# A change to a kernel

A Trainium2 kernel in raw Bass. Each change is traced through the code before it is run; then its result is given, and at the end why.

## The inputs

From the reference program:

~~~python
D_MODEL = 1024
BATCH = 1
SEQ = 512
DEPTH = 1
N_META = 16
EPS = 1e-6
DA_HEADS = 4
DA_HEAD_DIM = 64
DA_V_DIM = 2 * DA_HEAD_DIM
DA_WIDTH = DA_HEADS * DA_V_DIM
ROPE_THETA = 500000.0
ROPE_DIM = DA_HEAD_DIM // 4
Q_BLOCK = 128
GLA_HEADS = 4
GLA_DK = 64
GLA_DV = 128
GLA_WIDTH = GLA_HEADS * GLA_DV
GLA_GATE_RANK = 16
GLA_TAU = 16.0
GLA_CHUNK = 64
MIX_WIDTH = DA_WIDTH + GLA_WIDTH
IN_SIZES = (DA_HEADS * 2 * DA_HEAD_DIM, DA_HEADS * 2 * DA_HEAD_DIM, DA_WIDTH, GLA_HEADS * GLA_DK, GLA_HEADS * GLA_DK, GLA_WIDTH, GLA_WIDTH, GLA_GATE_RANK, GLA_GATE_RANK)
IN_WIDTH = sum(IN_SIZES)
PEER_HEADS = 8
PEER_NKEYS = 128
PEER_EXPERTS = PEER_NKEYS * PEER_NKEYS
PEER_KEY_DIM = 128
PEER_TOPK = 16
PEER_BLOCK = 256
POOL_WINDOWS = (2, 4, 8, 16)
POOL_GROUPS = len(POOL_WINDOWS)
POOL_WIDTH = D_MODEL
POOL_GROUP = POOL_WIDTH // POOL_GROUPS
SGU_CHUNK = 128
SGU_WIDTH = D_MODEL
SGU_HEADS = 8
SGU_HEAD_DIM = SGU_WIDTH // SGU_HEADS
N_BRANCHES = 2
D_FF = 2816
CONV_WIDTH = 3
def setup_inputs(seed=0):
    out = dict(first_inputs(seed))
    for name, value in second_inputs(seed + 1).items():
        if name != "x":
            out[name + "_2"] = value
    return out
def setup_inputs(seed=0):
    import zlib
    import numpy as np
    out = dict(_drawn_inputs(seed))
    spreads = {}
    factors = {'da_subln_w': 9.078,
     'gla_gate_b_f': 2.71,
     'gla_gate_b_b': 2.886,
     'gla_norm_w': 12.014,
     'final_norm_w': 7.257,
     'pool_scale_2': 8.485,
     'sgu_norm_2': 30.489,
     'b_spatial_2': 10.177,
     'conv_b_2': 4.41,
     'ple_norm_2': 200.0,
     'ln2_w': 12.604,
     'ffn_norm_2': 3.987}
    for name, (base, spread) in spreads.items():
        noise = np.random.default_rng([zlib.crc32(name.encode()), seed]).standard_normal(out[name].shape)
        drawn = base * np.exp(spread * noise) if base else spread * noise
        out[name] = jnp.asarray(drawn.astype(out[name].dtype))
    for name, factor in factors.items():
        out[name] = (out[name] * factor).astype(out[name].dtype)
    return out
~~~

## The kernel

This version passes the check below. Parts that the changes do not touch are left out, as marked.

~~~python
from contextlib import ExitStack
import concourse.bass as bass
import numpy as np
from concourse import mybir
P = 128
D = 1024
KC = D // P
T = 512
TT = T // P
M = 16
TM = T + M
HEADS = 4
DH = 64
# ... lines 14 to 26 left out
GS = 16.0
ISW = 1.0 / WS
# ... lines 29 to 48 left out
for _name, _n in (("ln1", 8), ("ln2", 8), ("final1", 8), ("mixn", 8), ("pscale", 8), ("sgun", 8), ("ffnn", 8),
                  ("plen", 8), ("final2", 8), ("convw", 6 * FC), ("convb", 2 * FC), ("subln", 1), ("glan", 1),
# ... lines 51 to 53 left out
NVEC = _at
# ... lines 55 to 91 left out
def build(nc, io, out):
# ... lines 93 to 95 left out
    with ctx:
        def sem(name):
            return ctx.enter_context(nc.semaphore(name))
        WORDS = 53200
        arena = ctx.enter_context(nc.sbuf_tensor("arena", [P, WORDS], f32))
        psum = ctx.enter_context(nc.psum_tensor("psum", [P, 8 * 512], f32))
        class Region:
            def __init__(self, start):
                self.at = self.top = start
            def take(self, n, dt=f32):
# ... lines 106 to 109 left out
                return v if dt is f32 else v.bitcast(dt)
        def v3(ap, a):
            return ap.rearrange("p (a b) -> p a b", a=a)
        def bank(b, n=512, off=0):
            return psum[:, b * 512 + off:b * 512 + off + n]
# ... lines 115 to 127 left out
        vec = base.take(NVEC)
# ... lines 129 to 140 left out
        X = v3(base.take(KC * TM), KC)
# ... lines 142 to 173 left out
        E = v3(Region(x_parts + HEADS * TM // 2).take(2 * T), 2)
        r = Region(first_end)
        E = [E[:, 0, :], E[:, 1, :], r.take(T)]
# ... lines 177 to 212 left out
        own_tok = psum[:, 6 * 512:8 * 512]
# ... lines 214 to 265 left out
        prw = v3(r.take(2 * T), 2)
# ... lines 267 to 269 left out
        pgs = v3(r.take(KC * T), KC)
        yout = v3(r.take(KC * T), KC)
# ... lines 272 to 304 left out
        inv_done, spread_done = sem("inv_done"), sem("spread_done")
        xn_done, xh_done, xl_done = sem("xn_done"), sem("xh_done"), sem("xl_done")
        squares_added = sem("squares_added")
        NORMS = ("ln1", "ln2", "mixn", "ffnn", "plen", "final2")
        ADDED = {"ln1": (3, 7), "ln2": (0, 5), "ffnn": (0, 5), "final2": (0, 5)}
        def roots_table(i):
            nc.scalar.activation(small[:, 48 + i:49 + i], EPSC, ACT.Sqrt)
        class Norm:
            def __init__(self, name, b, sums=None):
                self.i = NORMS.index(name)
                self.b, self.sums = b, b if sums is None else sums
                self.w, self.meta, self.double = VEC[name], name == "ln1", name == "mixn"
                self.cut = name != "final2"
                self.cols = TM if self.meta else T
                self.tiles = TT + 1 if self.meta else TT
                self.n = 2 * TT if self.double else self.tiles
                self.lo, self.hi = ADDED.get(name, (KC, KC))
                self.before = sum(ADDED[x][1] - ADDED[x][0] for x in NORMS[:self.i] if x in ADDED)
                self.sq = nsq1 if self.meta else nsq
                self.squares = xsq if self.double else self.sq
                self.std = (nstd1 if self.meta else nstd)[:, 0:self.n]
                self.inv = (ninv1 if self.meta else ninv)[:, 0:self.n]
# ... lines 327 to 333 stand in the diff
                    act.wait_ge(std_done, self.i + 1)
                    nc.scalar.activation(self.inv, self.std, ACT.Sqrt).then_inc(inv_done, 1)
                else:
                    act.wait_ge(ss_done, self.i + 1)
                    nc.scalar.activation(self.std, bank(self.sums, self.n), ACT.Sqrt, bias=EPSC,
                                         scale=1.0 / D).then_inc(std_done, 1)
                meanwhile()
                if self.cut:
                    for c in range(KC):
                        act.wait_ge(xn_done, self.i * KC + c + 1)
                        nc.scalar.activation(xh[:, c, 0:self.cols], self.sq[:, c, 0:self.cols],
                                             ACT.Copy).then_inc(xh_done, 1)
            def sum(self, pe, c):
                first = c == 0
# ... lines 348 to 361 left out
                    last.then_inc(ss_done, 1)
            def add_squares(self, eng, op):
                for c in range(self.lo + 1, self.hi + 1):
                    eng.wait_ge(sq_act, self.i * KC + c + 1)
                    if c > self.lo + 1:
                        eng.wait_ge(squares_added, self.before + c - self.lo - 1)
                    op.tensor_tensor(self.sq[:, self.lo, 0:self.cols], self.sq[:, self.lo, 0:self.cols],
                                     self.sq[:, c, 0:self.cols], ALU.add).then_inc(squares_added, 1)
            def spread(self, pe):
                pe.wait_ge(inv_done, self.i + 1)
                for at, b in ((TT, self.b), (0, self.b - 1)) if self.double else ((0, self.b),):
                    for t in range(self.tiles):
                        rows = P if t < TT else M
                        last = nc.tensor.matmul(psum[:, b * 512 + t * P:b * 512 + t * P + rows],
# ... lines 376 to 382 stand in the diff
                    dchain.link(nc.vector.tensor_scalar(moments[:, 0:TT], s1, EPS, None, ALU.add))
                    dchain.link(nc.vector.scalar_tensor_tensor(out=moments[:, TT:2 * TT], in0=moments[:, 0:TT], scalar=EPS,
                                                               in1=s2, op0=ALU.mult, op1=ALU.add))
                    nc.vector.reciprocal(self.std, moments).then_inc(std_done, 1)
                else:
                    dve.wait_ge(std_done, self.i + 1)
# ... lines 389 to 396 stand in the diff
                        nc.vector.scalar_tensor_tensor(
# ... lines 398 to 404 stand in the diff
            def wait_cut(self, pe, c=KC - 1):
                pe.wait_ge(xl_done, self.i * KC + c + 1)
        EPSC = small[:, 0:1]
        NLAM = small[:, 1:2]
        SUBW = small[:, 2:3]
        LAMP = small[:, 4:6]
        LAME = small[:, 6:8]
        nmx = small[:, 8:12]
        zs = small[:, 12:16]
        rzs = small[:, 16:24]
        vss = small[:, 24:32]
        vrs = small[:, 32:40]
        PSC = small[:, 56:64]
        one = ones[:, 0:1]
# ... lines 419 to 421 left out
        def cut_high(act, g, s):
            act.wait_ge(slab_in[s], g * 16 + 16)
            wait(act, slab_done, g * SLOTS + (s + 1 - SLOTS))
            nc.scalar.activation(wh[:, s, :], wraw[:, s, :], ACT.Copy, scale=WS).then_inc(high_cut, 1)
        def cut_high_scaled(act, g, s):
            act.wait_ge(slab_in[s], g * 16 + 16)
            wait(act, slab_done, g * SLOTS + (s + 1 - SLOTS))
            nc.scalar.activation(wh[:, s, :], wraw[:, s, :], ACT.Copy, scale=WS).then_inc(slab_read, 1)
            act.wait_ge(slab_read, g * SLOTS + (s + 1 - LOW_POOL))
            nc.scalar.activation(wraw[:, s, :], wraw[:, s, :], ACT.Copy, scale=WS).then_inc(high_cut, 1)
# ... lines 432 to 438 left out
        class Cuts:
            def __init__(self, eng, cut):
                self.eng, self.cut, self.n = eng, cut, 0
            def upto(self, n):
                while self.n <= min(n, N_END - 1):
                    self.cut(self.eng, self.n // SLOTS, slot(self.n))
                    self.n += 1
            def ahead(self, g, s):
                s += SLOTS - 1
                self.cut(self.eng, g + s // SLOTS, s % SLOTS)
# ... lines 449 to 465 left out
        def chunk(pe, n, sl, ps, sh=None, slo=None, kc=KC, meta=None, norm=None, half=None, cols=T):
            sh = xh if sh is None else sh
            slo = xl if slo is None else slo
            pe.wait_ge(low_cut, n + 1)
            for c in range(kc) if half is None else range(half * kc // 2, (half + 1) * kc // 2):
                if norm is not None:
# ... lines 472 to 474 left out
                if meta is not None:
                    last = parts(meta, *a, sh[:, c, T:TM], slo[:, c, T:TM], c == 0, c == kc - 1)
# ... lines 477 to 522 left out
        act_in = [sem(f"act_in{i}") for i in range(GRP)]
        g_stored, g_in = [sem(f"g_stored{i}") for i in range(2)], [sem(f"g_in{i}") for i in range(2)]
        gelu_out, gated_out, a_cut, expert_done, acc_out = (sem("gelu_out"), sem("gated_out"), sem("a_cut"),
                                                       sem("expert_done"), sem("acc_out"))
        own_turned, own_acted = sem("own_turned"), sem("own_acted")
        own_in = [sem(f"own_in{i}") for i in range(ROWS)]
        own_dotted, own_added = sem("own_dotted"), sem("own_added")
        a_high = sem("a_high")
        final1_out = sem("final1_out")
        pads, small_in = sem("pads"), sem("small_in")
        psc_out, window_out, y_out_, y_high = sem("psc_out"), sem("window_out"), sem("y_out_"), sem("y_high")
        WIN_STEPS = [sum((KC - 1 - i) // 2 + 1 for i in range(p)) for p in range(KC + 1)]
        zpool_out, pool_cut, y_cut = sem("zpool_out"), sem("pool_cut"), sem("y_cut")
        v_out, vsq_out, v_normed = sem("v_out"), sem("vsq_out"), sem("v_normed")
# ... lines 537 to 545 stand in the diff
        def pairs(x, odd):
            at = T if odd else P
            return A_at[x].rearrange("p (a b) -> p a b", a=2)[:, :, at:at + P]
        def expo(n, rows=P):
            b = 6 + n % 2 if n >= 2 else 1 + 2 * n
            return psum[0:rows, b * 512:(b + 1) * 512]
        def need_level_free(eng, h, li):
            if li <= NS:
                eng.wait_ge(lev_done, (h - 1) * len(UNITS) + UNITS.index(li) + 1)
            else:
                eng.wait_ge(wide_done, h)
        def opposite(first, second, s, side):
            n = T // (2 * s)
            gap = second.offset - first.offset + (s if side == 0 else -s)
# ... lines 560 to 562 left out
        def _(sp):
            sp.dma_start(X[:, :, T:TM], io["metaT"]).then_inc(meta_in, 16)
            for i in range(XL):
                c = slice(i * KC // XL, (i + 1) * KC // XL)
                sp.dma_start(X[:, c, 0:T], io["xT"][:, c, :]).then_inc(x_in[i], 16)
                if i == 0:
                    sp.dma_start(pick, io["pick"]).then_inc(picks_in, 16)
                    sp.dma_start(ident, io["ident"]).then_inc(picks_in, 16)
            sp.dma_start(vec, io["vec"]).then_inc(vecs_in, 16)
            for s in range(SLOTS):
                sp.dma_start(wraw[:, s, :], io["w"][s]).then_inc(slab_in[s], 16)
            for dst, name in ((ones, "ones"), (iota, "iota"), (perm, "perm"), (masks, "masks"), (ropec, "ropec"),
                              (ropes, "ropes"), (icnt, "icnt"), (io16, "io16"), (w2[0:DH], "w2"), (wz, "wz"),
                              (steps, "steps"), (strip8, "strip8")):
                sp.dma_start(dst, io[name]).then_inc(consts_in, 16)
            def slabs(lo, hi):
                with sp.Fori(lo // SLOTS, hi // SLOTS) as g:
                    for s in range(SLOTS):
                        sp.wait_ge(low_cut, g * SLOTS + (s + 1 - SLOTS))
                        sp.dma_start(wraw[:, s, :], io["w"][bass.ds(g * SLOTS + s, 1)].rearrange(
                            "a p n -> p (a n)")).then_inc(slab_in[s], 16)
            slabs(SLOTS, N_WO)
            for s in range(SLOTS):
                sp.wait_ge(lev_done, (HEADS - 1) * len(UNITS) + 1 + max(UNITS.index(2 * s), UNITS.index(2 * s + 1)))
                sp.dma_start(wraw[:, s, :], io["w"][N_WO + s]).then_inc(slab_in[s], 16)
            slabs(N_WO + SLOTS, N_PQ + SLOTS)
            sp.wait_ge(res_out, KC)
            sp.dma_start(keysT, io["keysT"]).then_inc(keys_in, 16)
            slabs(N_PQ + SLOTS, N_U + TAIL_AT // SLOTS * SLOTS + 2 * SLOTS)
            sp.wait_ge(g_done, GT * OCT * 2)
            for s in range(SLOTS):
                n = N_U + TAIL_AT // SLOTS * SLOTS + 2 * SLOTS + s
                sp.wait_ge(low_cut, n + 1 - SLOTS)
                sp.dma_start(wraw[:, s, :], io["w"][n]).then_inc(slab_in[s], 16)
            for s in range(GRP):
                sp.dma_start(vraw[:, s, :], io["v"][NK - GRP + s]).then_inc(vslab_in[s], 16)
            sp.wait_ge(g_stored[0], (GD + 1) // 2 * 16)
            sp.wait_ge(g_stored[1], GD // 2 * 16)
            def load_group(g, par, first=False):
                wait(sp, gated_out, (g - 1) * GRP)
                at = NK - GRP if first else (g - 1) * GRP
                sp.dma_start(GB[par], gmat[:, :, bass.ds(at * NT, GRP * NT)].rearrange(
# ... lines 605 to 607 left out
                for s in range(GRP):
                    sp.wait_ge(vlow_cut, g * GRP + (s + 1 - GRP))
                    sp.dma_start(vraw[:, s, :], io["v"][bass.ds(at + s, 1)].rearrange(
                        "a p n -> p (a n)")).then_inc(vslab_in[s], 16)
                    if not isinstance(g, int) or g > 1:
                        sp.wait_ge(gated_out, g * GRP + (s + 1 - GRP))
                    sp.wait_ge(act_stored[s], (g - 1) * 16 + 16)
                    sp.dma_start(act_s[:, s, :], early[bass.ds(at + s, 1)].rearrange(
                        "a p n -> p (a n)")).then_inc(act_in[s], 16)
            load_group(0, 0, first=True)
            load_group(1, 1)
            with sp.Fori(0, GROUPS // 2 - 2) as o:
                load_group(o * 2 + 2, 0)
                load_group(o * 2 + 3, 1)
            load_group(GROUPS - 2, 0)
            slabs(N_POOL, N_POOL + SLOTS)
            load_group(GROUPS - 1, 1)
            sp.wait_ge(acc_out, KC)
            sp.dma_start(wsT, io["wsT"]).then_inc(small_in, 16)
# ... lines 627 to 636 stand in the diff
        def _(pe):
            pe.wait_ge(picks_in, 32)
            n1 = Norm("ln1", 6)
            for c in range(KC):
                n1.sum(pe, c)
            pe.wait_ge(lam_step, 1)
            nc.tensor.matmul(bank(2, 2), pick[0:DH, TT:TT + 1].to_broadcast([DH, P]), LAMP[0:DH, :], start=True,
                             stop=True).then_inc(lam_step, 1)
            n1.spread(pe)
            def rope_swap(n):
                if n == 0:
                    pe.wait_ge(consts_in, 192)
                pe.wait_ge(rope_in, n + 1)
                src = q[:, n, :] if n < HEADS else k[:, n - HEADS, 0:T]
# ... lines 651 to 656 left out
            for n in range(N_Q, N_V):
# ... lines 658 to 661 left out
                elif n > N_Q + 1:
                    if n == N_Q + 2:
                        pe.wait_ge(lam_step, 3)
                    chunk(pe, n, slot(n), bank(n % 4), meta=bank(4 + n % 2, M) if n >= N_K else None)
# ... lines 666 to 668 left out
            for part in range(2):
# ... lines 670 to 673 left out
                for g in range(4):
                    n = N_V + 4 * part + g
                    pe.wait_ge(low_cut, n + 1)
                    for c in range(2):
                        w_h, w_l = wslab(slot(n), c, 512)
                        for t in range(5):
# ... lines 680 to 683 left out
                            last = parts(psum[0:P if t < TT else M, b * 512:(b + 1) * 512],
# ... lines 685 to 689 left out
            for c in range(KC):
                a = wzh[:, c, :], wzl[:, c, :]
                parts(psum[0:DH, 2 * 512:3 * 512], *a, xh[:, c, 0:T], xl[:, c, 0:T], c == 0, c == KC - 1)
                last = parts(psum[0:DH, 3 * 512:3 * 512 + M], *a, xh[:, c, T:TM], xl[:, c, T:TM], c == 0,
# ... lines 694 to 696 left out
            for n in range(N_GQ, N_GR):
# ... lines 698 to 700 left out
                chunk(pe, n, slot(n), bank((0, 1, 2, 1)[i]), meta=bank(0, M, (i - 2) * M) if n >= N_GK else None)
                if i == 0:
                    pe.wait_ge(z_out, 3)
                    for t in (TT, *range(TT)):
                        rows, cols = (P, slice(t * P, (t + 1) * P)) if t < TT else (M, slice(T, TM))
                        b = 4 + t if t < TT else 3
                        nc.tensor.matmul(psum[0:rows, b * 512:(b + 1) * 512], z32[0:DH, cols],
                                         w2[0:DH].rearrange("p h d -> p (h d)"), start=True,
                                         stop=True).then_inc(gate_mm, 1)
            def scores(turn):
                h, t = divmod(turn, TT)
                for c in range(2):
# ... lines 713 to 718 left out
                    nc.tensor.matmul(psum[:, at - half:at], a, k[rows, h, 0:half], start=True, stop=True)
                    nc.tensor.matmul(psum[:, at:at + half], a, k[rows, h, half:TM], start=True,
                                     stop=True).then_inc(score_done, 1)
            def turn_over(turn):
# ... lines 723 to 732 left out
                nc.tensor.transpose(psum[0:M, 6 * 512 + par * P:6 * 512 + (par + 1) * P],
# ... lines 734 to 831 left out
            for h in range(HEADS):
# ... lines 833 to 876 left out
                nc.tensor.matmul(psum[0:M, 2 * 512:3 * 512], KTm[0:DH, h, :], QTm[0:DH, :], start=True,
# ... lines 878 to 885 left out
            n2 = Norm("ln2", 3)
# ... lines 887 to 972 left out
            n4 = Norm("mixn", 7, sums=0)
# ... lines 974 to 1068 left out
            n5 = Norm("ffnn", 7)
# ... lines 1070 to 1105 left out
            n6 = Norm("plen", 0)
            for c in range(KC):
                n6.sum(pe, c)
            pe.wait_ge(p_cut, 2)
# ... lines 1110 to 1120 left out
            n7 = Norm("final2", 0)
            for n in range(N_PG, N_END):
# ... lines 1123 to 1130 left out
                if i:
                    n7.sum(pe, i - 1)
            n7.sum(pe, KC - 1)
            n7.spread(pe)
        @block.scalar
        def _(act):
# ... lines 1137 to 1139 left out
            n1 = Norm("ln1", 6)
# ... lines 1141 to 1149 left out
            for n in range(N_Q, N_V):
                cuts.upto(n + 3)
                act.wait_ge(slab_done, n + 1)
                if n < N_K:
                    nc.scalar.activation(q[:, n, :], bank(n % 4), ACT.Copy, scale=ISW / 8).then_inc(rope_in, 1)
                else:
                    nc.scalar.activation(k[:, n - N_K, T:TM], bank(4 + n % 2, M), ACT.Copy, scale=ISW)
                    nc.scalar.activation(k[:, n - N_K, 0:T], bank(n % 4), ACT.Copy, scale=ISW).then_inc(rope_in, 1)
            act.wait_ge(consts_in, 192)
            nc.scalar.activation(wzh.rearrange("p a b -> p (a b)"), wz, ACT.Copy, scale=WS).then_inc(wz_cut, 1)
            for part in range(2):
                cuts.upto(N_V + 4 * part + 7)
                act.wait_ge(slab_done, N_V + 4 * part + 4)
                dst = (dv, gv)[part]
                for t in range(5):
                    rows = P if t < TT else M
                    b = value_bank(part, t)
                    nc.scalar.activation(dst[0:rows, t, :], psum[0:rows, b * 512:(b + 1) * 512], ACT.Copy,
                                         scale=ISW).then_inc(values_out, 1)
            act.wait_ge(z_done, 1)
            act.wait_ge(pool_step, 2)
            nc.scalar.activation(z32[0:M, 0:T], psum[0:M, 2 * 512:3 * 512], ACT.Copy, scale=ISW).then_inc(z_out, 1)
            nc.scalar.activation(z32[32:32 + M, 1:T], psum[32:32 + M, 2 * 512:3 * 512 - 1], ACT.Copy,
                                 scale=ISW).then_inc(z_out, 1)
            nc.scalar.activation(z32[0:M, T:TM], psum[0:M, 3 * 512:3 * 512 + M], ACT.Copy,
                                 scale=ISW).then_inc(z_out, 1)
            def gated_out_of(n):
                cuts.upto(n + 3)
                act.wait_ge(slab_done, n + 1)
                for c in range(2):
                    rows = slice(DH * c, DH * (c + 1))
                    for half in range(2):
                        d = slice(DH * half, DH * (half + 1))
                        if n < N_GK:
                            last = nc.scalar.activation(gq[d, 2 * (n - N_GQ) + c, :], bank(n - N_GQ)[rows], ACT.Copy,
                                                        scale=ISW / 8)
                        else:
                            last = nc.scalar.activation(gk[d, 2 * (n - N_GK) + c, 0:T], bank(2 - (n - N_GK))[rows],
                                                        ACT.Copy, scale=ISW)
                return last
            def gate_tile(t):
                return (P, bank(4 + t)) if t < TT else (M, psum[0:M, 3 * 512:4 * 512])
# ... lines 1192 to 1198 left out
            for t in tiles_in:
                rows, _ = gate_tile(t)
                chain.link(nc.scalar.activation(gtmp[0:rows, t, :], gtmp[0:rows, t, :], ACT.Exp, scale=-1.0))
# ... lines 1202 to 1206 left out
            for i, t in enumerate(tiles_in):
                rows, _ = gate_tile(t)
                act.wait_ge(gate_out, i + 1)
                nc.scalar.activation(gTh[0:rows, t, :], gT[0:rows, t, :], ACT.Copy, scale=GS).then_inc(gate_act, 1)
            gated_out_of(N_GK + 1)
            for h in range(HEADS):
                for half in range(2):
                    last = nc.scalar.activation(gk[DH * half:DH * (half + 1), h, T:TM],
                                                bank(0, M, h // 2 * M)[DH * (h % 2):DH * (h % 2 + 1)], ACT.Copy,
                                                scale=ISW)
            last.then_inc(proj_out, 1)
            def turn_exp(turn):
                for c in range(2):
# ... lines 1220 to 1223 left out
                    nc.scalar.activation(pr[:, u % 4, :], psum[:, (2 * c + 1) * 512 - TM // 2:(2 * c + 1) * 512 + TM // 2], ACT.Exp,
# ... lines 1225 to 1227 left out
            for n in range(N_GR, N_WO):
                act.wait_ge(slab_done, n + 1)
                nc.scalar.activation(sgr[:, n - N_GR, :], bank(4 + n - N_GR), ACT.Tanh, scale=ISW / 2).then_inc(sig_out, 1)
                if 1 <= n - N_GR <= 2:
                    turn_exp(n - N_GR - 1)
            def turn_copy(turn):
# ... lines 1234 to 1237 left out
                nc.scalar.activation(aT[:, 0:TT, t * P:(t + 1) * P], v3(bank(4 + par), TT), ACT.Copy)
                nc.scalar.activation(aT[0:M, TT, t * P:(t + 1) * P],
                                     psum[0:M, 6 * 512 + par * P:6 * 512 + (par + 1) * P],
                                     ACT.Copy).then_inc(turn_out, 1)
            def head_out(h):
                act.wait_ge(av_done, TT * (h + 1))
                nc.scalar.activation(otmp[:, h, :], bank(7), ACT.Copy).then_inc(av_out, 1)
# ... lines 1245 to 1251 left out
            def step_exp(n):
                h, li = divmod(n, NSTEP)[0], STEPS[n % NSTEP]
                act.wait_ge(e_in, n + 1)
                if li == META:
                    if h >= 1:
                        act.wait_ge(wide_done, h)
                    dst = Em[0:DH, :]
                else:
# ... lines 1260 to 1262 left out
                    dst = E[u % len(E)]
                nc.scalar.activation(dst, expo(n, DH if li == META else P), ACT.Exp,
                                     scale=1.0 / (16 * GS)).then_inc(e_exp, 1)
# ... lines 1266 to 1269 left out
            nc.scalar.activation(Emm[0:DH, :], bank(2, HEADS * M)[0:DH], ACT.Exp,
                                 scale=1.0 / (16 * GS)).then_inc(em_exp, 1)
# ... lines 1272 to 1276 left out
            def head_roots(k):
                act.wait_ge(oss_done, k + 1)
                nc.scalar.activation(gstd[:, k, :], bank(SUM_BANKS[k], P), ACT.Sqrt, bias=EPSC,
                                     scale=1.0 / P).then_inc(ostd_out, 1)
            act.wait_ge(av_out, HEADS)
            def values_out_(h):
# ... lines 1283 to 1285 left out
                nc.scalar.activation(otmp[:, h, :], bank(3), ACT.Copy).then_inc(gav_out, 1)
            def near_copy(h):
# ... lines 1288 to 1291 left out
                nc.scalar.activation(Adiag[h % 2], v3(bank(4 + u % 2), TT), ACT.Copy).then_inc(lev_copied, 1)
            def pair_copy(h):
# ... lines 1294 to 1296 left out
                for odd in range(2):
                    nc.scalar.activation(pairs(h % 2, odd), src[:, odd::2, :], ACT.Copy).then_inc(lev_copied, 1)
            def wide_copy(h):
                act.wait_ge(wide_done, h + 1)
                for half in range(2):
                    off = T // 2 if half == 0 else 0
                    nc.scalar.activation(A[h % 2][:, 2 * half:2 * half + 2, off:off + 256], v3(bank(half), 2),
                                         ACT.Copy).then_inc(wide_out, 1)
                nc.scalar.activation(Am[h % 2][0:M, :], psum[0:M, 2 * 512:3 * 512], ACT.Copy).then_inc(wide_out, 1)
# ... lines 1306 to 1331 left out
            n2 = Norm("ln2", 3)
# ... lines 1333 to 1337 left out
            def query_out(m, n, side):
                act.wait_ge(slab_done, n + 1)
                wait(act, s_done, m - 1)
                nc.scalar.activation(pq[:, side, :], bank(side), ACT.Copy, scale=ISW).then_inc(pq_out, 1)
            def scores_out(m, head, hp, side):
                act.wait_ge(s_done, m + 1)
                wait(act, head_done, head - 1)
                nc.scalar.activation(s_[hp][:, side, :], bank(2 + side), ACT.Copy).then_inc(s_out, 1)
# ... lines 1346 to 1352 left out
            def early_gelu(e, n, x, b, k, buf=act_p, before=act_p):
# ... lines 1354 to 1358 left out
                nc.scalar.activation(buf[:, x, :], bank(b, ND), ACT.Gelu, scale=ISW).then_inc(gelu_out, 1)
            cuts.cut = cut_high_scaled
# ... lines 1361 to 1380 left out
            for v, b in enumerate(TURN_BANKS):
                act.wait_ge(idx_turned, v + 1)
                nc.scalar.activation(idxT[:, v, :], bank(b), ACT.Copy).then_inc(idxT_out, 1)
            for e in range(WOVEN + GAP, TILES_AT):
                spilled(e)
            cuts.cut = cut_high
            def low_half(e):
# ... lines 1388 to 1390 left out
                for j in range(OCT // 2, OCT):
                    tok = e * OCT + j
                    last = nc.scalar.activation(hot_low[b][:, j // QUAD, :, j % QUAD],
                                                hot_slab[b][:, j // QUAD, :, j % QUAD], ACT.Copy,
                                                scale=idxT[:, 2, tok:tok + 1])
                last.then_inc(low_out, 1)
            low_half(0)
            def tile_turn(t):
                par, e = t % 2, TILES_AT + t * TILE_U
                wait(act, g_stored[par], t // 2 * 16)
                for i in range(OCT):
# ... lines 1402 to 1404 left out
                    for half in range(2):
                        act.wait_ge(g_done, t * (2 * OCT) + (2 * i + half + 1))
                        lo = i * OCT + 4 * half
                        nc.scalar.activation(G[par][:, :, lo:lo + 4],
                                             v3(bank(2 * (i % 2) + half), 4).rearrange("p n i -> p i n"),
                                             ACT.Copy).then_inc(g_out, 1)
# ... lines 1411 to 1418 left out
            def value_high(g, s):
                act.wait_ge(vslab_in[s], g * 16 + 16)
                wait(act, expert_done, g * GRP + (s + 1 - GRP))
                nc.scalar.activation(vh[:, s, :], vraw[:, s, :], ACT.Copy, scale=WS).then_inc(vhigh_cut, 1)
            def gated_high(g, s):
                act.wait_ge(gated_out, g * GRP + (s + 1))
                nc.scalar.activation(Ah[:, s, :], at_s[:, s % 2, :], ACT.Copy).then_inc(a_high, 1)
# ... lines 1426 to 1452 left out
            n4 = Norm("mixn", 7, sums=0)
# ... lines 1454 to 1459 left out
            for n in range(N_POOL, N_SV):
# ... lines 1461 to 1464 left out
                nc.scalar.activation(zp[p % 2][:, 16:16 + T], bank(n % 4), ACT.Copy,
                                     scale=ISW).then_inc(zpool_out, 1)
            def gating_values_out(lo, half):
                cuts.upto(lo + 7)
                act.wait_ge(slab_done, lo + 4)
                for t in range(TT):
                    nc.scalar.activation(V2[:, 2 * t + half, :], bank(4 + t), ACT.Gelu,
                                         scale=ISW).then_inc(v_out, 1)
            gating_values_out(N_SV, 0)
            for n in range(N_WP, N_SV2):
                cuts.upto(n + 3)
                act.wait_ge(slab_done, n + 1)
                for o in range(2):
                    p, c = 2 * (n - N_WP) + o, 2 * (N_SV2 - 1 - n) + o
                    nc.scalar.activation(U2[:, c, :], bank(p % 4), ACT.Copy, scale=PSC[:, c:c + 1]).then_inc(
                        y_out_, 1)
                    act.wait_ge(y_out_, p + 1)
                    nc.scalar.activation(yh[:, c, :], U2[:, c, :], ACT.Copy).then_inc(y_high, 1)
# ... lines 1483 to 1489 left out
            nc.scalar.activation(vrs[:, 0:TT], vss[:, 0:TT], ACT.Sqrt, bias=EPSC,
                                 scale=1.0 / D).then_inc(vsq_out, 1)
            for n in range(N_SU, N_GA):
                cuts.upto(n + 3)
                act.wait_ge(slab_done, n + 1)
                nc.scalar.activation(U2[:, n - N_SU, :], bank(n % 2), ACT.Gelu, scale=ISW).then_inc(u_out, 1)
            act.wait_ge(sgu_cut, KC)
            for n in range(N_GA, N_WO2):
# ... lines 1498 to 1500 left out
                if i % 2 == 0:
                    act.wait_ge(slab_done, n + 1)
                    wait(act, branch_out, b - 1)
                    nc.scalar.activation(gat[:, b % 2, :], bank(n % 4), ACT.Sigmoid,
                                         scale=ISW).then_inc(gsig_out, 1)
            n5 = Norm("ffnn", 7)
# ... lines 1507 to 1512 left out
            def up_turn(i):
                for pair in range(2):
                    for side in range(2):
                        s = 2 * pair + side
                        cuts.ahead(i + N_UP // SLOTS, s)
                        act.wait_ge(slab_done, i * SLOTS + (N_UP + s + 1))
                        wait(act, conv_out, i * SLOTS + (s - 3))
                        nc.scalar.activation(upb[s][:, 2:2 + T], bank(s), ACT.Copy,
                                             scale=ISW).then_inc(up_out, 1)
                    act.wait_ge(conv_out, i * SLOTS + (2 * pair + 1))
                    nc.scalar.activation(cv[:, 3 * pair + 2, :], cv[:, 3 * pair, :],
                                         ACT.Gelu).then_inc(cgelu_out, 1)
            up_turn(0)
            with act.Fori(1, FC // 2) as i:
                up_turn(i)
            cuts.n += 2 * FC
            cuts.upto(N_DN + 6)
            with act.Fori(1, FC // SLOTS) as i:
# ... lines 1531 to 1537 stand in the diff
            for c in range(KC):
                act.wait_ge(down_out, c + 1)
                n6.square(c)
            def product_out(c):
                if c % 4 == 3:
                    act.wait_ge(slab_done, N_PP + c // 4 + 1)
                else:
                    act.wait_ge(ple_done, c - c // 4 + 1)
                nc.scalar.activation(yout[:, c, :], bank(c + 1 if c < KC - 1 else 1), ACT.Copy, scale=ISW).then_inc(pple_out, 1)
            cuts.upto(N_PG + 1)
            n6.act(act, lambda: [product_out(c) for c in range(3)])
            cuts.upto(N_PG + 2)
            for c in range(3, KC):
                product_out(c)
                if c == 4:
                    cuts.upto(N_PG + 3)
            n7 = Norm("final2", 0)
            for n in range(N_PG, N_END):
                cuts.upto(n + 3)
                c = n - N_PG
# ... lines 1558 to 1563 stand in the diff
            roots_table(n7.i)
# ... lines 1565 to 1570 stand in the diff
            cuts = Cuts(dve, cut_low)
            dve.wait_ge(vecs_in, 16)
            L = VEC["lam"]
            nc.vector.tensor_tensor(LAMP[0:DH, :], vec[0:DH, L:L + 4:2], vec[0:DH, L + 1:L + 4:2],
                                    ALU.mult).then_inc(lam_step, 1)
            f1, m1 = (vec[:, VEC[n]:VEC[n] + KC] for n in ("final1", "mixn"))
            dchain.link(nc.vector.memset(wpick, 0.0))
            nc.vector.memset(wpick[:, :, 6:7], 1.0 / D)
            nc.vector.scalar_tensor_tensor(out=wpick[:, :, 7], in0=f1, scalar=1.0 / D, in1=f1, op0=ALU.mult,
                                           op1=ALU.mult)
            nc.vector.tensor_tensor(w12, f1, m1, ALU.mult)
            n1 = Norm("ln1", 6)
            n1.add_squares(dve, nc.vector)
            dve.wait_ge(meta_in, 16)
# ... lines 1585 to 1587 left out
            n1.dve(dve, meanwhile=lambda: cuts.upto(2))
# ... lines 1589 to 1591 left out
            nc.vector.tensor_scalar(SUBW, vec[:, VEC["subln"]:VEC["subln"] + 1], 1.0 - LAM_INIT, None, ALU.mult)
            dve.wait_ge(consts_in, 192)
            def rope(n):
                dve.wait_ge(rope_out, n + 1)
                if n < HEADS:
                    dst, m = q[:, n, :], None
                else:
                    dst, m = k[:, n - HEADS, 0:T], k[:, n - HEADS, T:TM]
                a = nc.vector.tensor_tensor(rtmp[:, 0, :], bank(6), ropes[:, 0:T], ALU.mult)
                if m is not None:
                    a = nc.vector.tensor_tensor(rtmp[:, 1, 0:M], bank(7, M), ropes[:, T:TM], ALU.mult)
                a.then_inc(rope_mul, 1)
                a = nc.vector.tensor_tensor(dst, dst, ropec[:, 0:T], ALU.mult)
                if m is not None:
# ... lines 1606 to 1608 left out
                a = nc.vector.tensor_tensor(dst, dst, rtmp[:, 0, :], ALU.add)
                if m is not None:
# ... lines 1611 to 1622 left out
            for i, t in enumerate((TT, *range(TT))):
                rows, x = (P, bank(4 + t)) if t < TT else (M, psum[0:M, 3 * 512:4 * 512])
# ... lines 1625 to 1645 left out
            def scores_max(turn):
                for c in range(2):
                    u = 2 * turn + c
                    dve.wait_ge(score_done, u + 1)
                    nc.vector.tensor_reduce(nmx[:, u % 4:u % 4 + 1], psum[:, (2 * c + 1) * 512 - TM // 2:(2 * c + 1) * 512 + TM // 2],
                                            AX.X, ALU.max, negate=True).then_inc(max_done, 1)
# ... lines 1652 to 1735 left out
            for h in range(HEADS):
                head_norm(1, vec[:, VEC["glan"]:VEC["glan"] + 1], h)
            for n in range(N_WO, N_PQ):
# ... lines 1739 to 1741 left out
                nc.vector.scalar_tensor_tensor(out=X[:, c, 0:T], in0=bank(4 + n % 4), scalar=ISW,
                                               in1=X[:, c, 0:T], op0=ALU.mult,
                                               op1=ALU.add).then_inc(res_out, 1)
            Norm("ln2", 3).dve(dve)
# ... lines 1746 to 1754 left out
            def choose(head, sc, own):
# ... lines 1756 to 1798 left out
                settled(nc.vector.tensor_reduce(gsum[:, 0:TT], g3, AX.X, ALU.add))
# ... lines 1800 to 1803 left out
                for side in range(2):
                    last = nc.vector.tensor_reduce(tiles(idx_tok[:, side, :])[:, :, cols], sel4(side), AX.X, ALU.add)
# ... lines 1806 to 1813 left out
            def own_dots(lo, n):
                dve.wait_ge(own_turned, 1)
                for k in range(lo, lo + n):
# ... lines 1817 to 1819 left out
                    nc.vector.tensor_tensor_reduce(out=x, in0=x, in1=own_tok, scale=1.0, scalar=0.0, op0=ALU.mult,
# ... lines 1821 to 1936 left out
            for c in range(KC):
                dve.wait_ge(own_turned, c + 2)
                nc.vector.scalar_tensor_tensor(out=X[:, c, 0:T], in0=bank(c), scalar=ISW, in1=X[:, c, 0:T],
                                               op0=ALU.mult, op1=ALU.add).then_inc(acc_out, 1)
            n4 = Norm("mixn", 7, sums=0)
            n4.dve(dve)
            nc.vector.tensor_scalar(PSC, vec[:, VEC["pscale"]:VEC["pscale"] + KC], ISW, None,
                                    ALU.mult).then_inc(psc_out, 1)
            def cut_onto(src, h_, l_, done):
                dchain.link(nc.vector.tensor_copy(h_, src))
                nc.vector.tensor_tensor(l_, src, h_, ALU.subtract).then_inc(done, 1)
            for n in range(N_POOL, N_SV):
                p, c = n - N_POOL, N_SV - 1 - n
                cuts.upto(n + 3)
                if n == N_POOL:
                    dve.wait_ge(spread_done, n4.i + 2)
                    for cc in range(KC):
                        nc.vector.scalar_tensor_tensor(out=X[:, cc, 0:T], in0=X[:, cc, 0:T], scalar=f1[:, cc:cc + 1],
# ... lines 1955 to 1978 left out
            dve.wait_ge(small_in, 32)
            for n in range(N_SU, N_GA):
# ... lines 1981 to 1984 left out
                col = vec[:, VEC["sgun"] + h:VEC["sgun"] + h + 1]
# ... lines 1986 to 1993 left out
            for n in range(N_GA, N_WO2):
# ... lines 1995 to 1997 left out
                if i % 2:
                    dve.wait_ge(slab_done, n + 1)
                    dve.wait_ge(gsig_out, b + 1)
                    dst = V2[:, c, :] if b < KC else mtmp[:, b % 2, :]
                    nc.vector.scalar_tensor_tensor(out=dst, in0=bank(n % 4), scalar=ISW, in1=gat[:, b % 2, :],
# ... lines 2003 to 2007 left out
            for n in range(N_WO2, N_UP):
# ... lines 2009 to 2011 left out
                nc.vector.scalar_tensor_tensor(out=X[:, c, 0:T], in0=bank(n % 4), scalar=ISW,
                                               in1=X[:, c, 0:T], op0=ALU.mult,
                                               op1=ALU.add).then_inc(res2_out, 1)
            Norm("ffnn", 7).dve(dve)
            def conv(i, f, pair, side):
                s = 2 * pair + side
                dst = cv[:, 3 * pair + side, :]
                cw = lambda tap: vec[:, bass.ds(f + (VEC["convw"] + tap * 2 * FC + side * FC), 1)]
                cb = vec[:, bass.ds(f + (VEC["convb"] + side * FC), 1)]
                dve.wait_ge(up_out, i * SLOTS + (s + 1))
                dchain.link(nc.vector.tensor_scalar(dst, upb[s][:, 2:2 + T], cw(2), cb, ALU.mult, ALU.add))
                dchain.link(nc.vector.scalar_tensor_tensor(out=dst, in0=upb[s][:, 1:1 + T], scalar=cw(1), in1=dst,
                                                           op0=ALU.mult, op1=ALU.add))
                return nc.vector.scalar_tensor_tensor(out=dst, in0=upb[s][:, 0:T], scalar=cw(0), in1=dst,
# ... lines 2026 to 2054 left out
            dve.wait_ge(p_cut, 1)
            nc.vector.tensor_tensor(ptl, prw, pth, ALU.subtract).then_inc(p_cut, 1)
            cuts.upto(N_PP + 2)
            dve.wait_ge(slab_done, N_PP)
            for c in range(KC):
                nc.vector.scalar_tensor_tensor(out=X[:, c, 0:T], in0=bank(c), scalar=ISW,
                                               in1=X[:, c, 0:T], op0=ALU.mult,
                                               op1=ALU.add).then_inc(down_out, 1)
            cuts.upto(N_PG + 1)
            Norm("plen", 0).dve(dve)
            for n in range(N_PG, N_END):
                cuts.upto(n + 3)
                c = n - N_PG
                dve.wait_ge(pple_out, c + 1)
                dve.wait_ge(psig_out, c + 1)
# ... lines 2070 to 2076 stand in the diff
            nc.gpsimd.memset(z32[0:DH], 1.0).then_inc(pool_step, 1)
            pool.wait_ge(wz_cut, 2)
            nc.gpsimd.memset(rtmp, 0.0)
            pool.wait_ge(low_cut, N_WO)
            nc.gpsimd.memset(kt8, 0.0)
            for n in range(N_GR, N_WO):
                pool.wait_ge(slab_done, n + 1)
                for part in range(2):
                    at = part * SLOTS * D // 2 + slot(n) * D // 2
                    last = nc.gpsimd.memset(qt8[:, at:at + D // 2], 0.0)
            last.then_inc(pool_step, 1)
            pool.wait_ge(pool_step, 3)
            Norm("ln2", 3).add_squares(pool, nc.gpsimd)
            pool.wait_ge(low_cut, LOW_POOL)
            def own_fetch(k):
# ... lines 2092 to 2098 left out
                table = io["urows"] if k < PICKS else io["v"].rearrange("a p n -> (a p) n")
# ... lines 2100 to 2124 left out
            for p in range(KC):
# ... lines 2126 to 2132 left out
                for kk in range(c // 2 + 1):
                    w, n = 2 ** kk, WIN_STEPS[p] + kk
                    lo, dst = 2 * w - 1, win[p % 2][kk % 2]
                    if kk:
                        pool.wait_ge(window_out, n)
                    nc.gpsimd.tensor_tensor(dst[:, lo:16 + T], src[:, lo:16 + T], src[:, lo - w:16 + T - w],
                                            ALU.add).then_inc(window_out, 1)
                    src = dst
            pool.wait_ge(small_in, 32)
            w3 = v3(wsT, 8)
            nc.gpsimd.affine_select(out=w3, in_=w3, compare_op=ALU.is_ge, fill=0.0, base=0,
                                    pattern=[[0, 8], [1, P]], channel_multiplier=-1).then_inc(pool_step, 1)
            Norm("ffnn", 7).add_squares(pool, nc.gpsimd)
            pool.wait_ge(res2_out, KC)
# ... lines 2147 to 2152 stand in the diff
    ang = (pos[:, None] * inv[None, :].astype(np.float32)).astype(np.float32)
    ropec, ropes = np.ones((P, TM), np.float32), np.zeros((P, TM), np.float32)
    perm = np.zeros((P, P), np.float32)
    for c in range(2):
        for i in range(ROPE):
            a, b = DH * c + i, DH * c + ROPE + i
            ropec[a] = ropec[b] = np.cos(ang[:, i])
            ropes[a], ropes[b] = -np.sin(ang[:, i]), np.sin(ang[:, i])
            perm[a, b] = perm[b, a] = 1.0
    i = np.arange(P)
    masks = np.zeros((P, len(SMALL) + 1, P), np.uint32)
    masks[:, 0] = np.eye(P, dtype=np.uint32)
    for n, s in enumerate(SMALL):
        masks[:, n + 1] = (i[:, None] // (2 * s) == i[None] // (2 * s)) & (i[:, None] // s != i[None] // s)
# ... lines 2167 to 2169 left out
        before = (i[:, None] > i[None]) & (i[:, None] <= first[None])
# ... lines 2171 to 2181 left out
def layout(a):
# ... lines 2183 to 2191 left out
    cut = np.split(wi, np.cumsum([512, 512, 512, 256, 256, 512, 512, 16])[:].tolist(), axis=1)
    dq, dk, dvw, gqw, gkw, gvw, grw, zf, zb = cut
# ... lines 2194 to 2223 left out
    out = {
        "xT": fm(f["x"][0]), "metaT": fm(f["meta_tokens"]), "vec": np.concatenate(vecs, 1), "w": w,
# ... lines 2226 to 2229 left out
        "pT": fm(f["p_2"][0, 0]), **tables(),
    }
    return {n: np.ascontiguousarray(v) for n, v in out.items()}
def kernel(**inputs):
# ... lines 2234 to 2237 left out
    io = {n: nc.dram_tensor(f"in_{n}", v.shape, mybir.dt.from_np(v.dtype), kind="ExternalInput").ap()
          for n, v in arrays.items()}
    out = nc.dram_tensor("out", (P, KC, T), mybir.dt.float32, kind="ExternalOutput").ap()
    build(nc, io, out)
# ... lines 2242 to 2244 left out
~~~

## The check

Each version is built for the chip and then run in the instruction-level simulator with its race detector on. The run must end, and the outputs must be finite and agree with the reference within bounds. A version can fail by a data race, a semaphore race, a deadlock, NaN or inf, wrong values, a read of memory that it has not written, or a refusal by the build. The simulator fills memory that was never written with NaN and refuses most reads of bytes that still belong to an earlier tile.

## Change 1, to the kernel above

~~~diff
--- before.py
+++ after.py
@@ -327,7 +327,7 @@
             def square(self, c):
                 nc.scalar.activation(self.squares[:, c, 0:self.cols], X[:, c, 0:self.cols],
                                      ACT.Square).then_inc(sq_act, 1)
-                if c == KC - 2 and self.i < len(NORMS) - 1:
+                if c == KC - (1 if self.meta else 2) and self.i < len(NORMS) - 1:
                     roots_table(self.i)
             def act(self, act, meanwhile=lambda: None):
                 if self.double:
@@ -376,7 +376,7 @@
                                                 self.inv[0:rows, at + t:at + t + 1].to_broadcast([rows, P]),
                                                 ident[0:rows, 0:rows], start=True, stop=True)
                     last.then_inc(spread_done, 1)
-            def dve(self, dve, dst=None, done=None, meanwhile=lambda: None):
+            def dve(self, dve, dst=None, done=None, meanwhile=lambda: None, copied=lambda: None):
                 if self.double:
                     dve.wait_ge(ss_done, self.i + 1)
                     s1, s2 = (bank(self.sums, self.n)[:, j:self.n:2] for j in range(2))
@@ -389,8 +389,9 @@
                     nc.vector.reciprocal(self.inv, self.std).then_inc(inv_done, 1)
                 meanwhile()
                 dve.wait_ge(spread_done, self.i + 1 + (self.i > NORMS.index("mixn")))
+                copied()
                 inv = psum[:, self.b * 512:self.b * 512 + self.cols]
-                for c in range(KC + 1):
+                for c in range(KC + 1) if dst is None else range(SHARED, KC):
                     if c < KC:
                         o = dst[:, c, 0:T] if dst is not None else self.sq[:, c, 0:self.cols]
                         w = w12[:, c:c + 1] if self.double else vec[:, self.w + c:self.w + c + 1]
@@ -398,7 +399,7 @@
                             out=o, in0=X[:, c, 0:self.cols], scalar=w,
                             in1=inv, op0=ALU.mult,
                             op1=ALU.mult).then_inc(xn_done if self.cut else done, 1)
-                    if c and self.cut:
+                    if self.cut and c:
                         dve.wait_ge(xh_done, self.i * KC + c)
                         nc.vector.tensor_tensor(xl[:, c - 1, 0:self.cols], self.sq[:, c - 1, 0:self.cols],
                                                 xh[:, c - 1, 0:self.cols], ALU.subtract).then_inc(xl_done, 1)
@@ -537,9 +538,11 @@
         u_out, mix_done, mix_read, sgu_cut = sem("u_out"), sem("mix_done"), sem("mix_read"), sem("sgu_cut")
         gsig_out, branch_out, m_cut, res2_out = (sem("gsig_out"), sem("branch_out"), sem("m_cut"),
                                                  sem("res2_out"))
+        y_shared, SHARED = sem("y_shared"), 3
+        yinv = pgs[:, 0, :]
         up_out, conv_out, cgelu_out, ffn_cut = (sem("up_out"), sem("conv_out"),
                                                            sem("cgelu_out"), sem("ffn_cut"))
-        down_out, p_in, p_cut = sem("down_out"), sem("p_in"), sem("p_cut")
+        down_out, p_cut = sem("down_out"), sem("p_cut")
         pple_out = sem("pple_out")
         psig_out, ple_done, ple_out, y_out, stored = (sem("psig_out"), sem("ple_done"), sem("ple_out"),
                                                       sem("y_out"), sem("stored"))
@@ -627,10 +630,13 @@
             sp.dma_start(bsp, io["bsp"].partition_broadcast(P)).then_inc(small_in, 16)
             slabs(N_POOL + SLOTS, N_UP + SLOTS)
             sp.wait_ge(res2_out, KC)
-            sp.dma_start(prw, io["pT"]).then_inc(p_in, 16)
+            sp.dma_start(prw, io["pT"]).then_inc(small_in, 16)
             slabs(N_UP + SLOTS, N_END)
-            for c in range(KC):
-                sp.wait_ge(y_out, c + 1)
+            for c in (SHARED, 0, SHARED + 1, SHARED + 2, 1, SHARED + 3, 2, *range(SHARED + 4, KC)):
+                if c < SHARED:
+                    sp.wait_ge(y_shared, SHARED + 2 + c)
+                else:
+                    sp.wait_ge(y_out, c - SHARED + 1)
                 sp.dma_start(out[:, c, :], yout[:, c, :]).then_inc(stored, 16)
             sp.wait_ge(stored, 16 * KC)
         @block.tensor
@@ -1531,7 +1537,7 @@
                 for s in range(SLOTS):
                     cuts.ahead(i + N_DN // SLOTS, s)
             cuts.n += (FC // SLOTS - 1) * SLOTS
-            act.wait_ge(p_in, 16)
+            act.wait_ge(small_in, 48)
             nc.scalar.activation(pth, prw, ACT.Copy).then_inc(p_cut, 1)
             cuts.upto(N_PP + 2)
             n6 = Norm("plen", 0)
@@ -1558,6 +1564,9 @@
                 if c:
                     act.wait_ge(ple_out, c)
                     n7.square(c - 1)
+                    if c <= SHARED:
+                        nc.scalar.activation(yout[:, c - 1, :], X[:, c - 1, 0:T], ACT.Copy,
+                                             scale=vec[:, n7.w + c - 1:n7.w + c]).then_inc(y_shared, 1)
                 act.wait_ge(slab_done, n + 1)
                 nc.scalar.activation(pgs[:, c, :], bank(2 + c % 4), ACT.Sigmoid,
                                      scale=ISW).then_inc(psig_out, 1)
@@ -1565,6 +1574,8 @@
             act.wait_ge(ple_out, KC)
             n7.square(KC - 1)
             n7.act(act)
+            act.wait_ge(spread_done, len(NORMS) + 1)
+            nc.scalar.activation(yinv, psum[:, n7.b * 512:n7.b * 512 + T], ACT.Copy).then_inc(y_shared, 1)
         @block.vector
         def _(dve):
             dchain.eng = dve
@@ -2070,7 +2081,7 @@
                 dchain.link(nc.vector.tensor_tensor(ptmp[:, c % 2, :], yout[:, c, :], pgs[:, c, :], ALU.mult))
                 nc.vector.tensor_tensor(X[:, c, 0:T], X[:, c, 0:T], ptmp[:, c % 2, :],
                                         ALU.add).then_inc(ple_out, 1)
-            Norm("final2", 0).dve(dve, dst=yout, done=y_out)
+            Norm("final2", 0).dve(dve, dst=yout, done=y_out, copied=lambda: dve.wait_ge(y_shared, SHARED + 1))
         @block.gpsimd
         def _(pool):
             nc.gpsimd.memset(EPSC, EPS).then_inc(pool_step, 1)
@@ -2147,6 +2158,9 @@
             for z in upb:
                 nc.gpsimd.memset(z[:, 0:2], 0.0).then_inc(pads, 1)
             Norm("final2", 0).add_squares(pool, nc.gpsimd)
+            pool.wait_ge(y_shared, SHARED + 1)
+            for c in range(SHARED):
+                nc.gpsimd.tensor_tensor(yout[:, c, :], yout[:, c, :], yinv, ALU.mult).then_inc(y_shared, 1)
 def tables():
     inv = np.power(np.float32(500000.0), -np.arange(0, 2 * ROPE, 2, dtype=np.float32) / np.float32(2 * ROPE))
     pos = np.concatenate([np.arange(M, TM), np.arange(M)]).astype(np.float32)
~~~

### Trace

1. The hunks in order.
 - `square`: for ln1, `roots_table` moves from c=6 to c=7 (column `small[:, 48]`).
 - `dve`: a new `copied` callback, a loop of `range(SHARED, KC)` when `dst` is given, and a reordered `if`.
 - Names: `y_shared`, `SHARED = 3` and `yinv = pgs[:, 0, :]` are added; `p_in` is removed.
 - Sync queue: `prw` now increments `small_in`; the output stores take a new order and new waits.
 - Scalar: waits `small_in` 48; three copies into `yout[:, 0..2]`; one copy of bank 0 into `yinv`.
 - Vector: final2 passes a wait on `y_shared` as `copied`.
 - Pool: three in-place multiplies on `yout[:, 0..2]`.

2. `roots_table`. It reads EPSC and writes a scratch column of its own. Moving it after the eighth square only makes that read later, so any order with the Pool memset of EPSC that held at c=6 on the same FIFO also holds at c=7. For the other norms, `KC - 2` is unchanged, and final2 (i=5) is still excluded by `self.i < len(NORMS) - 1`. This closes.

3. The loop in `dve`. With `dst` None it is range(9) as before, and `self.cut and c` equals `c and self.cut`. Only final2 passes `dst`. There c runs 3,4,5,6,7, always below KC, and `self.cut` is False, so five products are written and `y_out` ends at 5. `SHARED` is assigned in `build` after the class body but before any block body calls the method, so the closure finds it.

4. Store counts. The order is 3, 0, 4, 5, 1, 6, 2, then range(7, 8), which is all eight chunks once. Chunk 3 waits `y_out` 1, chunk 4 waits 2, chunk 5 waits 3, chunk 6 waits 4, chunk 7 waits 5; that matches five increments. Chunks 0, 1, 2 wait `y_shared` 5, 6, 7. Increments: Scalar copies at c=1,2,3 give 3, the `yinv` copy gives 4, and Pool gives 5, 6, 7. The final `stored` of 128 is still reached.

5. Can a `y_shared` wait be met by the wrong increment? Scalar and Pool both increment it. Pool's first increment comes after `pool.wait_ge(y_shared, SHARED + 1)`, so value 4 can only mean all four Scalar increments. The Vector wait for 4 likewise needs all four. Values 5, 6, 7 come from three Pool instructions. The Trainium skill describes the GpSimd queue as strict FIFO, with completion joined over all eight cores, and each multiply reads only its own chunk and `yinv`. The waits of the stores are therefore tied to chunks 0, 1, 2 in turn.

6. Does the early Scalar write to `yout[:, c-1, :]` hit data still needed? `product_out` wrote that chunk and the Vector engine reads it in `ptmp = yout * pgs`. That read is linked before the add that raises `ple_out`. Trip c=1: `act.wait_ge(ple_out, 1)`, square of chunk 0, copy to `yout[:, 0]`. Trip c=3: `ple_out` 3, copy to chunk 2. Trip c=4: no copy. The last trip has none either. X chunk c-1 is also final at that count, since the same add raised `ple_out`, and final2 only reads X. The overwrite is ordered.

7. The scale operand `vec[:, n7.w + c - 1:n7.w + c]` is a [128, 1] fp32 SBUF slice, which ScalarE takes as a per-partition pointer. Its bytes come from the `vec` load; the Vector block waits `vecs_in` 16 first, and Scalar has since waited on `ple_out` from that engine. The order is transitive.

8. `yinv` lies over `pgs[:, 0, :]`, fp32 of 512 columns, the width of the copied bank slice. Its last reader is the Vector product at c=0; Scalar waits `ple_out` KC before `n7.square(KC - 1)`, well before the copy. Its earlier writer is Scalar's sigmoid on c=0, which that product waited for through `psig_out`. No later sigmoid writes chunk 0.

9. Bank 0. final2 has b=0, so sums and spread share it. PE's spread waits `inv_done` 6, which follows Scalar's root through `std_done`. `spread_done` totals: six norms plus one extra for mixn, 7. Scalar waits `len(NORMS) + 1` = 7; Vector waits 5 + 1 + 1 = 7. Does Vector then read bank 0 beside Scalar? The skill says two engines on one bank and quadrant collide, reads against reads included. `copied()` stands after the `spread_done` wait and before the first product, and waits `y_shared` 4, raised on completion of Scalar's copy. The collision is closed by that line.

10. Deadlock at the tail: Scalar root, Vector reciprocal, PE spread, Scalar copy, then Vector and Pool, then stores. Nothing earlier in the chain waits on something later. Pool's wait comes after its final2 `add_squares`, so the sums PE needs are already issued.

11. Pool operands: `yout` and `yinv` are both in SBUF, so the ban on PSUM for GpSimd is respected. Vector writes chunks 3 to 7 at the same time, disjoint from 0 to 2. Values: X·w, then times 1/rms, the same product as before in another rounding order.

12. `small_in`. The loads of `wsT` and `bsp` give 32, `prw` gives 48. Could `prw` help to meet a wait for 32? Its issue follows `sp.wait_ge(res2_out, KC)`. The Vector wait for 32 precedes its own `res2_out` increments, so it is past. The Pool wait for 32 precedes the `affine_select` on `wsT`, which raises `pool_step`; the consumer's wait is in lines left out, but the spatial mixing feeding `res2_out` needs that masked `wsT`. Scalar's 48 needs all three loads. Vector's read of `prw` follows `p_cut` 1. The removed `p_in` has no remaining printed use, and `y_shared` takes its place in the semaphore count.

13. Weighing: no fault follows from the printed lines. The riskiest new access is Scalar's read of bank 0 beside Vector's products, closed by `dve.wait_ge(y_shared, SHARED + 1)`. Next is the reuse of `small_in`, closed by the `res2_out` wait, with one link in lines left out. The forecast is a pass.

Verdict before the run: it passes the check (chance of passing: 88 in 100).

### Result

The version passed the check. It also gave the right result on a Trainium2 chip.

## Why change 1 passed

A near version failed with a data race:

~~~text
PsumBankConflict: PSUM bank conflict (core 0): Activation READ(psum) and the earlier DVE READ(psum) both use PSUM bank 0, partitions 0-31, and nothing orders them: the earlier instruction is DVE instruction #2703 and engine Activation is only synchronized with DVE instructions through #2698.
[cut]
~~~

From that version to this one:

~~~diff
--- before.py
+++ after.py
@@ -377,5 +377,5 @@
                                                 ident[0:rows, 0:rows], start=True, stop=True)
                     last.then_inc(spread_done, 1)
-            def dve(self, dve, dst=None, done=None, meanwhile=lambda: None):
+            def dve(self, dve, dst=None, done=None, meanwhile=lambda: None, copied=lambda: None):
                 if self.double:
                     dve.wait_ge(ss_done, self.i + 1)
@@ -390,4 +390,5 @@
                 meanwhile()
                 dve.wait_ge(spread_done, self.i + 1 + (self.i > NORMS.index("mixn")))
+                copied()
                 inv = psum[:, self.b * 512:self.b * 512 + self.cols]
                 for c in range(KC + 1) if dst is None else range(SHARED, KC):
@@ -2081,5 +2082,5 @@
                 nc.vector.tensor_tensor(X[:, c, 0:T], X[:, c, 0:T], ptmp[:, c % 2, :],
                                         ALU.add).then_inc(ple_out, 1)
-            Norm("final2", 0).dve(dve, dst=yout, done=y_out)
+            Norm("final2", 0).dve(dve, dst=yout, done=y_out, copied=lambda: dve.wait_ge(y_shared, SHARED + 1))
         @block.gpsimd
         def _(pool):
~~~

The easiest place to break is PSUM bank 0 at the end of final2. Once the spread matmuls land, Scalar copies it with `nc.scalar.activation(yinv, psum[:, n7.b * 512:n7.b * 512 + T], ACT.Copy)`, while Vector's products read the same columns as `in1=inv`. Without `copied()`, both wait only for `spread_done` 7, which orders neither against the other. The PSUM page counts reads against reads on one bank and quadrant as a collision.

`copied()` stands between that wait and the products. For final2 it is `dve.wait_ge(y_shared, SHARED + 1)`, that is 4: three scaled copies plus the `yinv` copy. Pool's own increments come only after its wait for 4, so they cannot fill the count. Vector therefore starts after Scalar's read has completed.

The near version lacked only this callback, its call and its argument. Its message reports an Activation read and an earlier DVE read of bank 0, partitions 0-31, unordered: Activation was synchronized with DVE through #2698, the conflicting read was #2703. Likely #2698 is the reciprocal that feeds the spread and #2703 one of the five products of `range(SHARED, KC)`; the message does not name the lines. The rule comes from the message and the PSUM page. This version also gave the right result on a chip; the near version's chip behaviour is not run.

The trace in hindsight. The forecast was right. Step 9 decided it: both engines wait for `spread_done` 7 and read bank 0, and `copied()` waits for `y_shared` 4 before the first product. The near version's message confirms that risk.

Step 11 is false in "in another rounding order": the Vector instruction multiplies X by w, then by inv, and the new path does Scalar's X·w, then Pool's product with `yinv`, the same order.

Step 12 leaned on left-out lines for the mask's consumer. The result settles that doubt for the check: the reuse of `small_in` raised no race. The printed lines already help, since `prw` is issued only after `res2_out` KC, which follows Vector's own `dve.wait_ge(small_in, 32)`.

To carry over. When a change gives a second engine a read of a PSUM bank that another engine already reads after the same semaphore, check for a wait that orders the two reads, since reads against reads also conflict.
